# A change to a kernel

A Trainium2 kernel in raw Bass for eight cores. Each change is traced through the code before it is run; then its result is given, and at the end why.

## The inputs

From the reference program:

~~~python
D_MODEL = 1024
BATCH = 16
SEQ = 256
DEPTH = 1
DEC_BATCH = 8
DEC_SEQ = 1024
GRID_W = 64
CHUNK = 64
EPS = 1e-6
N_MOD = 9
D_FF = 2816
GLA_HEADS = 4
GLA_DK = 128
GLA_DV = 256
GLA_LOWRANK = 16
GLA_TAU = 16.0
GLA_QK = GLA_HEADS * GLA_DK
GLA_V = GLA_HEADS * GLA_DV
SSD_HEADS = 16
SSD_HEAD_DIM = 64
SSD_GROUPS = 2
SSD_STATE = 128
SSD_INNER = SSD_HEADS * SSD_HEAD_DIM
SSD_BC = SSD_GROUPS * SSD_STATE
SSD_CONV_DIM = SSD_INNER + 2 * SSD_BC
CONV_K = 3
D_MIX = GLA_V + SSD_INNER
IN_SIZES = (GLA_QK, GLA_QK, GLA_V, GLA_V, GLA_LOWRANK, GLA_LOWRANK,
            SSD_INNER, SSD_CONV_DIM, SSD_HEADS, SSD_HEADS)
N_IN = sum(IN_SIZES)
def setup_inputs(seed: int = 0) -> dict:
    key = jax.random.key(seed)
    ks = jax.random.split(key, 32)
    f32 = jnp.float32
    nrm = lambda k, shape, scale: jax.random.normal(k, shape, f32) * scale
    dt0 = jnp.exp(jax.random.uniform(ks[20], (DEPTH, 2, SSD_HEADS), f32,
                                     math.log(1e-3), math.log(1e-1)))
    return {
        'x_prompt': nrm(ks[0], (BATCH, SEQ, D_MODEL), 1.0),
        'x_sample': nrm(ks[1], (DEC_BATCH, DEC_SEQ, D_MODEL), 1.0),
        'state_gla': nrm(ks[2], (DEC_BATCH, DEPTH, 2, GLA_HEADS, GLA_DK, GLA_DV), 1.0),
        'state_ssd': nrm(ks[3], (DEC_BATCH, DEPTH, 2, SSD_HEADS, SSD_HEAD_DIM, SSD_STATE), 0.1),
        'c': nrm(ks[4], (DEC_BATCH, D_MODEL), 1.0),
        'c_ctx': nrm(ks[5], (D_MODEL,), 1.0),
        'norm_ffn1': 1.0 + nrm(ks[6], (DEPTH, D_MODEL), 0.02),
        'norm_mix': 1.0 + nrm(ks[7], (DEPTH, D_MODEL), 0.02),
        'norm_ffn2': 1.0 + nrm(ks[8], (DEPTH, D_MODEL), 0.02),
        'w_mod': nrm(ks[9], (DEPTH, D_MODEL, N_MOD * D_MODEL), 0.5 * D_MODEL ** -0.5),
        'b_mod': nrm(ks[10], (DEPTH, N_MOD * D_MODEL), 0.02),
        'ffn1_w_in': nrm(ks[11], (DEPTH, D_MODEL, 2 * D_FF), D_MODEL ** -0.5),
        'ffn1_w_out': nrm(ks[12], (DEPTH, D_FF, D_MODEL), D_FF ** -0.5),
        'ffn2_w_in': nrm(ks[13], (DEPTH, D_MODEL, 2 * D_FF), D_MODEL ** -0.5),
        'ffn2_w_out': nrm(ks[14], (DEPTH, D_FF, D_MODEL), D_FF ** -0.5),
        'w_in': nrm(ks[15], (DEPTH, D_MODEL, N_IN), D_MODEL ** -0.5),
        'gla_w_a2': nrm(ks[16], (DEPTH, 2, GLA_LOWRANK, GLA_QK), GLA_LOWRANK ** -0.5),
        'gla_b_a': nrm(ks[17], (DEPTH, 2, GLA_QK), 0.1),
        'gla_norm_w': 1.0 + nrm(ks[18], (DEPTH, GLA_DV), 0.02),
        'conv_w': nrm(ks[19], (DEPTH, CONV_K, CONV_K, SSD_CONV_DIM), 1.0 / CONV_K),
        'conv_b': nrm(ks[21], (DEPTH, SSD_CONV_DIM), 0.02),
        'dt_bias': dt0 + jnp.log(-jnp.expm1(-dt0)),
        'a_log': jnp.log(jax.random.uniform(ks[22], (DEPTH, 2, SSD_HEADS), f32, 1.0, 16.0)),
        'd_skip': 1.0 + nrm(ks[23], (DEPTH, SSD_HEADS), 0.1),
        'ssd_norm_w': 1.0 + nrm(ks[24], (DEPTH, SSD_INNER), 0.02),
        'w_out': nrm(ks[25], (DEPTH, D_MIX, D_MODEL), D_MIX ** -0.5),
        'final_norm': 1.0 + nrm(ks[26], (D_MODEL,), 0.02),
    }
~~~

## The kernel

This version passes the check below. Parts that the changes do not touch are left out, as marked.

~~~python
import contextlib
import numpy as np
import concourse.bass as bass
import concourse.mybir as mybir
from concourse.bass_utils import run_bass_kernel_spmd
F32 = mybir.dt.float32
BF16 = mybir.dt.bfloat16
AF = mybir.ActivationFunctionType
ALU = mybir.AluOpType
D = 1024
TOK = 1536
NCH = 12
# ... lines 13 to 30 left out
    def inc(self, name, *key):
        return self._up(1, name, key)
    def dma(self, name, *key):
        return self._up(16, name, key)
    def at(self, name, *key):
        value = self.table[(name,) + key] if self.table else 1
        return self._sem(name), value
class Banks:
# ... lines 39 to 45 left out
    def take(self, b, kind, *key):
        before = self.last.get(b)
        self.last[b] = (kind,) + key
        self.noted[(kind,) + key] = b
        if before is None:
            return []
        name = self.freed[before[0]]
        sem, value = self.sig.at(name, *before[1:])
        if self.known.get(name, 0) >= value:
            return []
        self.known[name] = value
        return [(sem, value)]
    def ap(self, b):
        return self.ps[:, b * 512:(b + 1) * 512]
    def of(self, kind, *key):
        return self.ap(self.table[(kind,) + key] if self.table else 0)
# ... lines 62 to 64 left out
    def take(self, nelem, dt, align=512):
        self.off = (self.off + align - 1) // align * align
        o = self.base + self.off
        self.off += nelem * _esize(dt)
        assert self.off <= self.size, (self.off, self.size)
        return view(self.sb, o, nelem, dt)
# ... lines 71 to 92 left out
def program(table):
    nc = bass.Bass("TRN2", target_bir_lowering=False)
    def din(name, shape):
        return nc.dram_tensor(name, list(shape), F32, kind="ExternalInput").ap()
    def dout(name, shape):
        return nc.dram_tensor(name, list(shape), F32, kind="ExternalOutput").ap()
# ... lines 99 to 122 left out
    with contextlib.ExitStack() as es:
        sb = es.enter_context(nc.sbuf_tensor("SB", [128, SB_BYTES // 4], F32))
        ps = es.enter_context(nc.psum_tensor("PS", [128, 4096], F32))
        sig = Signals(nc, es, table.get("signals", {}))
        at, inc, dma = sig.at, sig.inc, sig.dma
        banks = Banks(ps, sig, table.get("banks", {}), {
# ... lines 129 to 132 left out
            "rec": "Srec", "str": "Sst", "bb": "eL", "yin": "yadd", "byf": "t1", "byb": "t2",
            "bz": "zs", "yt0": "yT0", "yt1": "yT1", "yo0": "yst0", "yo1": "yst1"})
# ... lines 135 to 150 left out
        for i in range(NSLOT):
            A.off = (A.off + 511) // 512 * 512
            slot_off.append(A.off)
# ... lines 154 to 162 left out
        ARENA = SB_BYTES - arena0
        BC_BYTES = 9 * 512
# ... lines 165 to 181 left out
            def take(self, key, until):
                i = self.turn % NSLOT
                self.turn += 1
                before, self.until[i] = self.until[i], until
                self.noted[key] = i
                return i, ([at(*before)] if before else [])
# ... lines 188 to 193 left out
        MA = Room(sb, arena0, ARENA - BC_BYTES)
# ... lines 195 to 208 left out
        class Mix:
            def __init__(self, w, T0, NT, seqs, v, is2d):
                self.w, self.T0, self.NT, self.seqs, self.v, self.is2d = w, T0, NT, seqs, v, is2d
# ... lines 212 to 214 left out
                self.PADN = 1188 if is2d else 516
                self.taps = [(ky, kx) for ky in range(3) for kx in range(3)] if is2d else [(1, kx) for kx in range(3)]
# ... lines 217 to 219 left out
                MM = Room(sb, o_mm, 20480) if is2d else Room(sb, arena0 + ARENA - BC_BYTES - 20480, 20480)
                MA.size = ARENA - BC_BYTES - (0 if is2d else 20480)
# ... lines 222 to 229 left out
                for b in range(2):
                    MA.off = (MA.off + 511) // 512 * 512
                    o_set.append(MA.off)
                    self.vtok.append(c3(256))
                    self.rs.append(c3(256))
                    self.qi.append([c3(128), c3(128)])
                    self.kit.append([c3(128), c3(128)])
# ... lines 237 to 239 left out
                self.lh = [c4v(MA.take(512, BF16)) for _ in range(3 if is2d else 2)]
                self.ll = [c4v(MA.take(512, BF16)) for _ in range(3 if is2d else 2)]
                if not is2d:
                    self.z_own = MA.take(1024, F32)
                self.Sst_store = [c3(256) for _ in range(2)]
                if is2d:
# ... lines 246 to 249 left out
                else:
                    self.qT, self.kT = [MA.take(512, BF16)], [MA.take(512, BF16)]
                    self.ki = [[c4v(MA.take(512, BF16))] for _ in range(2)]
                    self.Sg = [[MA.take(256, F32) for _ in range(2)] for _ in seqs]
                f3 = lambda n, f: MM.take(n, F32).rearrange("p (c f) -> p c f", f=f)
                self.T_l = [f3(512, 128) for _ in range(2)]
                self.T_Eq = [f3(512, 128) for _ in range(2)]
                self.T_Ek = [f3(512, 128) for _ in range(2)]
                self.comb = [MM.take(NCK * 128, BF16).rearrange("p (c f) -> p c f", f=128) for _ in range(2)]
                self.T_og = [MM.take(512, BF16).rearrange("p (c f) -> p c f", f=256) for _ in range(2)]
                self.T_og.append(cst[:, 384:640].bitcast(BF16).rearrange("p (c f) -> p c f", f=256))
                self.T_gjunk = [MM.take(256, BF16) for _ in range(2)]
                self.ends = [MM.take(4 * NCK, F32, 64).rearrange("p (d c j) -> p d c j", d=2, j=2) for _ in range(2)]
                self.wst = [MM.take(2 * NCK, F32, 64).rearrange("p (d c) -> p d c", d=2) for _ in range(2)]
                self.T_sq = [MM.take(8, F32, 32) for _ in range(4)]
                MA.off = o_set[0]
                self.padv = MA.take(6 * self.PADN, BF16).rearrange("p (j t) -> p j t", j=6)
                assert MA.off <= o_set[1]
                MA.off = o_set[1]
                self.xcBC = MA.take(2 * NT, BF16).rearrange("p (j t) -> p j t", j=2)
                self.x_tok = c3(512)
                self.B_tok = c3(128)
                self.T_junk = MA.take(512, BF16)
                if is2d:
                    self.ssacc = MA.take(2 * NCK, F32, 256)
                assert MA.off <= o_oT
                MA.off = o_oT
                self.yz = [c3(512) for _ in range(2)]
                MA.off = o_front
                self.xcX = MA.take(4 * NT, BF16).rearrange("p (j t) -> p j t", j=4)
                MM.off = 0
                self.Ss = [[MM.take(512, F32) for _ in range(2)] for _ in seqs]
                self.SM = MM.take(2 * 4 * NCK * 8, F32).rearrange("p (d k c h) -> p d k c h", d=2, k=4, c=NCK)
                MM_ph = MM.off
                self.diag = [MM.take(9 * 128, BF16).rearrange("p (t f) -> p t f", t=9) for _ in range(2)]
                MM.off = MM_ph
                self.T_eL = [MM.take(512, F32).rearrange("p (h t) -> p h t", h=4) for _ in range(2)]
                self.T_scr = [MM.take(512, BF16).rearrange("p (h t) -> p h t", h=4) for _ in range(2)]
                self.T_xw = [[MM.take(512, BF16) for _ in range(2)] for _ in seqs]
                if not is2d:
                    self.ssacc = MM.take(2 * NCK, F32, 256)
                MA.off = o_set[0]
                self.Sstore = [c3(512) for _ in range(2)]
# ... lines 293 to 301 stand in the diff
                MA.off = o_set[1]
                self.sst = MA.take(NCK, F32, 256)
                self.rsd = MA.take(NCK, F32, 256)
                self.T_yn = [MA.take(512, BF16) for _ in range(2)]
                if is2d:
                    self.NS = 14
                    self.gate_s = {0: [(0, 0)], 1: [(1, 0)], 2: [(0, 1)], 3: [(1, 1)]}
                    self.qk_s = {0: [("q", 0)], 1: [("k", 0)], 2: [("q", 1)], 3: [("k", 1)]}
                    self.d1_s = {2: [(0, 0)], 3: [(1, 0)], 4: [(0, 1)], 5: [(1, 1)]}
                    self.vr_s = {4: [0], 6: [1], 7: [2], 8: [3], 9: [4], 10: [5], 11: [6], 12: [7]}
                    self.rs_s = {7: [0, 1], 8: [2], 9: [3], 10: [4], 11: [5], 12: [6], 13: [7]}
                    self.kt_s = {8: [0], 9: [1]}
                    self.chain_s = {0: [0, 1], 1: [2, 3], 2: [4, 5], 3: [6, 7]}
                    self.po_s = {4: [0], 5: [1, 2], 6: [3]}
                    self.xc_s = {s: [divmod(s, 2)] for s in range(12)}
                else:
                    self.NS = 8
                    self.gate_s = {0: [(0, 0), (1, 0)]}
                    self.qk_s = {0: [("q", 0)], 1: [("k", 0)]}
                    self.d1_s = {2: [(0, 0), (1, 0)]}
                    self.vr_s = {2: [0], 4: [1], 5: [2], 6: [3]}
                    self.rs_s = {4: [0], 5: [1], 6: [2], 7: [3]}
                    self.kt_s = {5: [0]}
                    self.chain_s = {0: [0], 1: [1]}
                    self.po_s = {2: [0], 3: [1]}
                    self.xc_s = {s: [(s, 0)] for s in range(6)}
                self.units = [(c, d, half) for c in range(NCK) for d in range(2) for half in range(2)]
            def tok(self, tl):
                return slice(self.T0 + tl * 512, self.T0 + (tl + 1) * 512)
            def chunk(self, c):
                return slice(self.T0 + c * 128, self.T0 + (c + 1) * 128)
            def ssd_weights(self, g, j):
                if j < 4:
                    return slots.of(("X", self.w, g), 8, 512)[:, :, j * 128:(j + 1) * 128]
                return slots.of(("BC", self.w, g), 8, 256)[:, :, (j - 4) * 128:(j - 3) * 128]
            def xc(self, j):
                return self.xcX[:, j, :] if j < 4 else self.xcBC[:, j - 4, :]
            def conv_channel(self, g, j):
                return (g * 4 + j) if j < 4 else (8 + g if j == 4 else 10 + g)
            def pad_at(self, j, tl, dy=0, dx=0):
                if self.is2d:
                    pv = self.padv[:, j, :].rearrange("p (r w) -> p r w", r=18)
                    return pv[:, 8 * tl + 1 + dy:8 * tl + 9 + dy, 1 + dx:65 + dx]
                pv = self.padv[:, j, :].rearrange("p (s w) -> p s w", s=2)
                return pv[:, :, 1 + dx:257 + dx]
            def rows(self, a):
                return a.rearrange("p (r w) -> p r w", r=(8 if self.is2d else 2))
# ... lines 349 to 351 left out
            def zs(self, g, c):
                own = self.NCK // 2
                if c >= own:
                    if self.is2d:
                        return hT[:, 2 * (c - own):2 * (c - own) + 2, 0:512].bitcast(F32)
                    z = self.z_own[:, 512 * (c - own):512 * (c - own + 1)]
                elif c > 0:
                    z = self.yz[g][:, 2 * c:2 * c + 2, :].rearrange("p c f -> p (c f)").bitcast(F32)
                else:
                    z = cst[:, 640:1152]
                return z.rearrange("p (j f) -> p j f", j=2)
# ... lines 363 to 372 left out
            def out_slot(self, c):
                return max(4 * c + 3, self.nstep - 1 + 2 * c)
            def carried(self, c):
                return [d for d in (1, 0) if not self.first(d, c)]
            def at_slot(self, ui, after):
                return [c for c in range(self.NCK) if self.out_slot(c) + after == ui]
# ... lines 379 to 383 left out
        f256 = lambda a: a.rearrange("p (c f) -> p c f", f=256)
# ... lines 385 to 394 left out
        def pe_prog(e):
            def begin(kind, *key, bank=None):
                b = banks.next() if bank is None else bank
                for w in banks.take(b, kind, *key):
# ... lines 399 to 419 left out
            def ffn(i):
                for b, jj, t in FF_IN:
# ... lines 422 to 426 left out
                    for kind, c0 in (("g", jj * 128), ("u", 256 + jj * 128)):
                        bk = begin(kind, i, b, jj, t)
                        acc(bk, [(sv[:, k, c0:c0 + 128], hT[:, k, t * 512:(t + 1) * 512]) for k in range(8)]) \
                            .then_inc(*inc("f_" + kind, i, b, jj, t))
# ... lines 431 to 498 left out
            def begin_front(kind, *key):
                return begin(kind, *key, bank=3 + banks.next(5))
            def gla_front(M, h, s):
# ... lines 502 to 509 left out
                for kind, tl in M.qk_s.get(s, ()):
# ... lines 511 to 513 left out
                    c0 = 0 if kind == "q" else 128
                    bk = begin_front(kind, w, h, tl)
                    acc(bk, [(sA[:, k, c0:c0 + 128], hT[:, k, M.tok(tl)]) for k in range(8)]) \
                        .then_inc(*inc("f_" + kind, w, h, tl))
# ... lines 518 to 530 left out
                for c4 in M.kt_s.get(s, ()):
# ... lines 532 to 537 left out
                    for d, kind in ((0, "cF"), (1, "cB")):
                        bk = begin_front(kind, w, h, c4)
# ... lines 540 to 542 left out
                        ins.then_inc(*inc("f_" + kind, w, h, c4))
            def gla_back(M, h, s):
# ... lines 545 to 558 left out
                for c2 in M.po_s.get(s, ()):
                    if c2 == 0:
                        e.wait_ge(*at("Sgst", w, h, nseq - 1, 1, M.nstep - 1))
                    po3 = f256(begin("po", w, h, c2, bank=c2 % 3))
                    for cc in range(2):
                        c = c2 * 2 + cc
                        pairs = [(M.comb[b][:, c, :], M.vtok[b][:, c, :])]
                        for d in range(2):
                            if not M.first(d, c):
                                pairs.append((M.qi[b][d][:, c, :], M.Sst_store[d][:, c, :]))
# ... lines 569 to 593 left out
            def ssd(M, g):
# ... lines 595 to 633 left out
                def st_A(u):
                    c, d, half = u
                    c0 = d * 16 + 8 * g + 4 * half
                    bb = begin("bb", w, g, u, bank=M.units.index(u) % 2)
# ... lines 638 to 645 left out
                def from_states(c):
                    gc = slice(c * 128, (c + 1) * 128)
                    for d in M.carried(c):
                        kind = ("byf", "byb")[d]
                        e.wait_ge(*at("Sst", w, g, d, c))
                        e.matmul(begin(kind, w, g, c, bank=next_misc()), CT[:, gc], M.Sstore[d][:, c, :],
                                 start=True, stop=True).then_inc(*inc("f_" + kind, w, g, c))
# ... lines 653 to 673 left out
                st_A(M.units[0])
                st_A(M.units[1])
                for ui, u in enumerate(M.units):
                    c, d, half = u
                    if ui < M.nstep:
                        states_across(ui)
                        recur(ui)
                    if ui + 2 < len(M.units):
                        st_A(M.units[ui + 2])
                    if ui % 4 == 0:
                        yin = begin("yin", w, g, c, bank=4 + c % 3)
                    e.wait_ge(*at("scr", w, g, u))
                    for h4 in range(4):
                        hh = half * 4 + h4
                        ins = e.matmul(yin[:, hh * 64:(hh + 1) * 64], M.T_scr[ui % 2][:, h4, :],
# ... lines 689 to 698 left out
                    for c_ in M.at_slot(ui, 0):
# ... lines 700 to 767 left out
        def act_prog(e):
# ... lines 769 to 799 left out
            def gla_front(M, h, s):
# ... lines 801 to 810 left out
                for kind, tl in M.qk_s.get(s - 1, ()):
                    e.wait_ge(*at("f_" + kind, w, h, tl))
                    dst, sc = (M.qT, 128.0 ** -0.5) if kind == "q" else (M.kT, 1.0)
                    e.activation(dst[tl], banks.of(kind, w, h, tl), AF.Copy, scale=sc).then_inc(*inc(kind + "T", w, h, tl))
# ... lines 815 to 825 left out
            def gla_back(M, h, s):
# ... lines 827 to 840 left out
                for c2 in M.po_s.get(s - 1, ()):
                    po3, sq = f256(banks.of("po", w, h, c2)), M.T_sq[c2]
# ... lines 843 to 863 left out
                for d in range(2):
                    bk = banks.of("cum", M.w, g, d)
                    e.wait_ge(*at("ncum", M.w, g, d))
                    e.activation(M.SM[:, d, 1], f8(bk[:, 0:n8]), AF.Exp)
                    e.activation(M.SM[:, d, 2], f8(bk[:, n8:2 * n8]), AF.Exp).then_inc(*inc("wend", M.w, g, d))
                    for r in range(2):
                        ins = e.activation(M.SM[64 * r:64 * r + 64, d, 3, :, 0:4],
                                           f8(bk[64 * r:64 * r + 64, 2 * n8:3 * n8])[:, :, r:8:2], AF.Exp)
                    ins.then_inc(*inc("cumS", M.w, g, d))
            def ssd(M, g):
                w, NCK, NTL = M.w, M.NCK, M.NTL
                if g > 0:
                    ssd_cum(M, g)
                    ssd_pad(M, g, [(j, tl) for j in range(6) for tl in range(NTL)])
                for j in range(6):
                    ci = M.conv_channel(g, j)
                    for tl in range(NTL):
                        e.wait_ge(*at("f_cv", w, g, j, tl))
                        e.activation(M.xc(j)[:, tl * 512:(tl + 1) * 512], banks.of("cv", w, g, j, tl), AF.Silu,
                                     bias=colsB[:, 108 + ci:109 + ci]).then_inc(*inc("xc", w, g, j, tl))
                for c in range(NCK):
                    e.wait_ge(*at("f_bz", w, g, c))
                    e.activation(M.zs(g, c), f256(banks.of("bz", w, g, c)), AF.Silu).then_inc(*inc("zs", w, g, c))
                    if c % 2 == 1:
                        e.wait_ge(*at("f_xt1", w, g, c))
                        e.copy(M.x_tok[:, c, :], banks.of("xt1", w, g, c).bitcast(BF16)[:, 0:512]) \
                            .then_inc(*inc("xtok1", w, g, c))
                for c4 in range(NCK // 4):
                    e.wait_ge(*at("f_cb", w, g, c4))
                    e.copy(M.CB[:, c4 * 4:c4 * 4 + 4, :], f128(banks.of("cb", w, g, c4))).then_inc(*inc("CB", w, g, c4))
                def exps(ui, u):
                    c, d, half = u
                    e.wait_ge(*at("f_bb", w, g, u))
                    if ui >= 2:
                        e.wait_ge(*at("scr", w, g, M.units[ui - 2]))
                    for h4 in range(4):
                        hh = half * 4 + h4
                        ins = e.activation(M.T_eL[ui % 2][:, h4, :], banks.of("bb", w, g, u)[:, h4 * 128:(h4 + 1) * 128],
                                           AF.Exp, bias=M.SM[:, d, 0, c, hh:hh + 1])
                    ins.then_inc(*inc("eL", w, g, u))
                def store_states(i):
                    for si, d, c, on in M.steps(i):
# ... lines 906 to 917 stand in the diff
                        o = g * NCK + c
                        e.activation(M.T_junk, M.yz[g][:, c, :], AF.Square, accum_out=M.ssacc[:, o:o + 1]) \
                            .then_inc(*inc("ssq", w, g, c))
            e.wait_ge(*at("cols"))
            e.activation(scT, cols[:, 72:88], AF.Silu).then_inc(*inc("scT"))
            def x_tile(t):
                for c in range(4 * t, 4 * t + 4):
                    e.wait_ge(*at("f_x1", c))
                    e.copy(xT[:, 4:8, c * 128:(c + 1) * 128],
                           banks.of("x1", c).rearrange("p (k t) -> p k t", k=4)).then_inc(*inc("xT1", c))
            x_tile(0)
            norm_squares(0, 0, sq8)
            x_tile(1)
            norm_rstd(0, 0)
            norm_squares(0, 1, sq8)
            x_tile(2)
            norm_rstd(0, 1)
            norm_squares(0, 2, sq8)
            norm_rstd(0, 2)
            e.wait_ge(*at("bcT", 3))
            e.activation(a_bc, a_bc, AF.Exp).then_inc(*inc("aexp"))
            e.wait_ge(*at("derived", 0))
            for t in range(3):
                norm_apply(0, t)
            ffn(0)
            for t in range(3):
                norm_mod(1, t)
            for M in MIX:
                w = M.w
                e.wait_ge(*at("dt_raw", w))
                e.activation(M.dt, M.dt, AF.Exp).then_inc(*inc("dt_e", w))
                e.wait_ge(*at("dt_e", w))
                e.activation(M.dt, M.dt, AF.Ln, bias=1.0).then_inc(*inc("dt", w))
                e.wait_ge(*at("dtmax", w))
                e.activation(M.dta, M.dta, AF.Ln).then_inc(*inc("lndt", w))
                for h in range(5):
                    if h == 4:
                        ssd_cum(M, 0)
                    for s in range(M.NS + 1):
                        if h > 0:
                            gla_back(M, h - 1, s)
                        if h < 4:
                            gla_front(M, h, s)
# ... lines 961 to 998 left out
        def dve_prog(e):
            def mod_add(hb):
                e.wait_ge(*at("f_mod", hb))
                e.tensor_tensor(modT[:, hb * 4:hb * 4 + 4, :],
                                banks.of("mod", hb)[:, 0:8].rearrange("p (j v) -> p j v", v=2),
                                cols[:, hb * 4:hb * 4 + 4].unsqueeze(2).to_broadcast([128, 4, 2]), ALU.add) \
                    .then_inc(*inc("modT", hb))
            def mod_derived(i, hb):
                e.wait_ge(*at("modT", hb))
                nw = cols[:, 88 + 8 * i:96 + 8 * i].unsqueeze(2).to_broadcast([128, 8, 2])
                e.scalar_tensor_tensor(sclT[:, i], modT[:, (3 * i + 1) * 8:(3 * i + 2) * 8, :], 1.0, nw, ALU.add, ALU.mult) \
                    .then_inc(*inc("derived", i))
            def mod_gate(i, hb):
                e.wait_ge(*at("modT", hb))
                e.tensor_scalar(gatT[:, i], modT[:, (3 * i + 2) * 8:(3 * i + 3) * 8, :], 0.5 if i != 1 else 1.0, None,
                                ALU.mult).then_inc(*inc("gate", i))
            def norm_scale(i, t):
                e.wait_ge(*at("rstd", i, t))
                for k in range(8):
# ... lines 1018 to 1020 left out
                    e.tensor_tensor(tmp_of(i, n), xT[:, k, t * 512:(t + 1) * 512], rstd_of(i, t), ALU.mult) \
                        .then_inc(*inc("tm", i, t, k))
            def residual(key, i, m, v, t0, t):
                xs = xT[:, m, t0 + t * 512:t0 + (t + 1) * 512]
                e.wait_ge(*at("f_o", *key))
                e.scalar_tensor_tensor(xs, banks.of("o", *key), gatT[:, i, m, v:v + 1], xs, ALU.mult, ALU.add) \
                    .then_inc(*inc("xres", *key))
            def ffn(i):
                for n, (b, jj, t) in enumerate(FF_IN):
                    e.wait_ge(*at("sgt", i, b, jj, t))
                    e.wait_ge(*at("f_u", i, b, jj, t))
                    e.tensor_tensor(actT[:, 2 * b + jj, t * 512:(t + 1) * 512], tmp[n % 3],
                                    banks.of("u", i, b, jj, t), ALU.mult).then_inc(*inc("actT", i, b, jj, t))
# ... lines 1034 to 1074 left out
            def gla_front(M, h, s):
# ... lines 1076 to 1089 left out
                for d, c4 in M.d1_s.get(s - 1, ()):
# ... lines 1091 to 1097 left out
                    e.tensor_tensor(qi[d][:, cs, :], qT, Eq, ALU.mult).then_inc(*inc("qi0", w, h, d, c4))
                    e.wait_ge(*at("Ek", w, h, d, c4))
                    e.tensor_tensor(ki, kT, Ek, ALU.mult).then_inc(*inc("ki0", w, h, d, c4))
# ... lines 1101 to 1104 left out
                    if c4 == NC4 - 1:
                        NCK = M.NCK
                        e.wait_ge(*at("ki", w, h, d, c4))
                        if d == 0:
                            e.tensor_tensor(wst[:, 0, 1:NCK], ends[:, 0, 1:NCK, 0], ends[:, 0, 0:NCK - 1, 1], ALU.mult) \
                                .then_inc(*inc("wst", w, h, d))
                        else:
                            e.tensor_tensor(wst[:, 1, 0:NCK - 1], ends[:, 1, 0:NCK - 1, 1], ends[:, 1, 1:NCK, 0], ALU.mult) \
                                .then_inc(*inc("wst", w, h, d))
                for c4 in M.kt_s.get(s - 1, ()):
# ... lines 1115 to 1120 left out
                    e.tensor_tensor(comb[:, cs, :], f128(banks.of("cF", w, h, c4)),
                                    tri2b.unsqueeze(1).to_broadcast([128, 4, 128]), ALU.mult).then_inc(*inc("cF", w, h, c4))
# ... lines 1123 to 1126 left out
            def gla_back(M, h, s):
                w, b = M.w, h % 2
                for i in M.chain_s.get(s, ()):
                    for si, d, c, on in M.steps(i):
# ... lines 1131 to 1139 left out
                        else:
                            scale = M.egref(M.ends[b], d, c) if i == 0 else M.wst[b][:, d, c:c + 1]
                            e.wait_ge(*at("Sgst", w, h, si, d, i))
                            e.scalar_tensor_tensor(S, S, scale, kv, ALU.mult, ALU.add).then_inc(*inc("Sg", w, h, si, d, i))
                        if i == M.nstep - 1 and M.seqs[si][2] is not None:
                            e.wait_ge(*at("Sg", w, h, si, d, i))
                            e.tensor_scalar(S, S, M.dlast(M.ends[b], d, c), None, ALU.mult).then_inc(*inc("Sfin", w, h, si, d))
                for c2 in M.po_s.get(s - 2, ()):
                    po3, sq = f256(banks.of("po", w, h, c2)), M.T_sq[c2]
# ... lines 1149 to 1153 left out
                    for cc in range(2):
                        ins = e.scalar_tensor_tensor(M.T_og[c2 % 3][:, cc, :], po3[:, cc, :], sq[:, 4 + cc:5 + cc],
                                                     M.rs[b][:, c2 * 2 + cc, :], ALU.mult, ALU.mult)
                    ins.then_inc(*inc("og", w, h, c2))
            def ssd_border(M, g):
                if M.is2d:
# ... lines 1160 to 1165 left out
            def ssd_diag(M, g, j):
# ... lines 1167 to 1170 left out
                e.tensor_tensor(M.diag[j % 2][:, 0:nt, :], identB.unsqueeze(1).to_broadcast([128, nt, 128]),
                                colsB[:, o:o + (nt - 1) * 12 + 1:12].unsqueeze(2).to_broadcast([128, nt, 128]), ALU.mult) \
                    .then_inc(*inc("diag", M.w, g, j))
            def ssd_cum(M, g):
                n8 = M.NCK * 8
                for d in range(2):
# ... lines 1177 to 1179 left out
                    e.scalar_tensor_tensor(M.SM[:, d, 0], f8(banks.of("cum", M.w, g, d)[:, 0:n8]), -1.0, M.dta[:, :, cl],
                                           ALU.mult, ALU.add).then_inc(*inc("ncum", M.w, g, d))
                    e.wait_ge(*at("wend", M.w, g, d))
                    e.tensor_tensor(M.SM[:, d, 2], M.SM[:, d, 2], M.dt[:, :, cl], ALU.mult).then_inc(*inc("wdt", M.w, g, d))
            def ssd(M, g):
                w, NCK, NTL = M.w, M.NCK, M.NTL
                if g > 0:
                    ssd_cum(M, g)
                    e.wait_ge(*at("ssq", w, g - 1, NCK - 1))
                    ssd_border(M, g)
                    ssd_diag(M, g, 0)
                    ssd_diag(M, g, 1)
                for j in range(2, 6):
                    ssd_diag(M, g, j)
                for c in range(0, NCK, 2):
                    e.wait_ge(*at("f_xt0", w, g, c))
                    e.tensor_copy(M.x_tok[:, c, :], banks.of("xt0", w, g, c).bitcast(BF16)[:, 0:512]) \
                        .then_inc(*inc("xtok0", w, g, c))
                for c4 in range(NCK // 4):
                    e.wait_ge(*at("f_bt", w, g, c4))
                    e.tensor_copy(M.B_tok[:, c4 * 4:c4 * 4 + 4, :],
                                  f128(banks.of("bt", w, g, c4).bitcast(BF16)[:, 0:512])).then_inc(*inc("btok", w, g, c4))
                e.tensor_tensor(M.dskD[:, 0], identB.unsqueeze(1).to_broadcast([128, 4, 128]),
                                dskH[:, 4 * g:4 * g + 4].unsqueeze(2).to_broadcast([128, 4, 128]), ALU.mult)
                e.tensor_tensor(M.dskD[:, 1], identB.unsqueeze(1).to_broadcast([128, 4, 128]),
                                dskL[:, 4 * g:4 * g + 4].unsqueeze(2).to_broadcast([128, 4, 128]), ALU.mult) \
                    .then_inc(*inc("dskD", w, g))
                for si, (cs, init, oidx) in enumerate(M.seqs):
                    for d in range(2):
                        if init == "zero":
                            if g > 0:
                                e.wait_ge(*at("nss", w, g - 1, len(M.seqs) - 1, 1, 3))
                            e.memset(M.Ss[si][d], 0.0).then_inc(*inc("Szero", w, g, si, d))
                def recur(i):
                    for si, d, c, on in M.steps(i):
                        if on:
                            if M.first(d, c):
                                e.wait_ge(*at("Szero", w, g, si, d))
                            else:
                                e.wait_ge(*at("f_str", w, g, d, c))
                            e.wait_ge(*at("f_rec", w, g, si, d, i))
                            for q in range(4):
                                S = M.Ss[si][d][:, q * 128:(q + 1) * 128]
                                ins = e.scalar_tensor_tensor(S, S, M.SM[:, d, 3, c, q:q + 1],
                                                             banks.of("rec", w, g, si, d, i)[:, q * 128:(q + 1) * 128],
                                                             ALU.mult, ALU.add)
# ... lines 1226 to 1234 stand in the diff
                    e.wait_ge(*at(("t1", "t2")[d], w, g, c))
# ... lines 1236 to 1243 stand in the diff
                    e.wait_ge(*at("zs", w, g, c))
                    e.tensor_tensor(f256(M.yz[g][:, c, :]), f256(t), M.zs(g, c), ALU.mult).then_inc(*inc("yz", w, g, c))
                e.wait_ge(*at("wdt", w, g, 1))
                e.wait_ge(*at("xtok0", w, g, NCK - 2))
                e.wait_ge(*at("cumS", w, g, 1))
                e.wait_ge(*at("xtok1", w, g, NCK - 1))
                for ui in range(len(M.units) + 4):
                    if ui < len(M.units):
                        u = M.units[ui]
                        c, d, half = u
                        if ui % 16 == 0:
                            e.wait_ge(*at("CB", w, g, c // 4))
                        e.wait_ge(*at("eL", w, g, u))
                        if ui >= 2:
                            e.wait_ge(*at("f_scr", w, g, M.units[ui - 2]))
                        e.tensor_tensor(M.T_scr[ui % 2], M.T_eL[ui % 2], M.CB[:, c, :].unsqueeze(1).to_broadcast([128, 4, 128]),
                                        ALU.mult).then_inc(*inc("scr", w, g, u))
                    if ui < M.nstep:
# ... lines 1262 to 1269 stand in the diff
                e.tensor_tensor(M.sst, M.ssacc[:, 0:NCK], M.ssacc[:, NCK:2 * NCK], ALU.add).then_inc(*inc("sst", w))
                e.wait_ge(*at("rsd", w))
                for c in range(NCK):
                    for g in range(2):
                        if c > 0:
                            e.wait_ge(*at("f_yt%d" % g, w, c - 1))
                        e.scalar_tensor_tensor(M.T_yn[g], M.yz[g][:, c, :], M.rsd[:, c:c + 1],
                                               snw_bc[:, g * 512:(g + 1) * 512], ALU.mult, ALU.mult).then_inc(*inc("yn", w, c, g))
                        if g == 0:
                            e.wait_ge(*at("f_yt0", w, c))
                            e.tensor_copy(M.yT[:, 0:4, c * 128:(c + 1) * 128],
                                          banks.of("yt0", w, c).bitcast(BF16)[:, 0:512].rearrange("p (j t) -> p j t", j=4)) \
                                .then_inc(*inc("yT0", w, c))
                if w == 1:
                    norm_scale(2, 0)
                outproj_ssd(M)
            e.wait_ge(*at("consts", 2))
            e.tensor_copy(cstb, cst)
            e.wait_ge(*at("f_rt"))
            bk = banks.of("rt")
            e.tensor_copy(cols[:, 0:120], bk[:, 0:120])
            e.tensor_copy(cols[:, 120:240], bk[:, 128:248]).then_inc(*inc("cols"))
            e.wait_ge(*at("cols"))
            def x_tile(t):
                for c in range(4 * t, 4 * t + 4):
                    e.wait_ge(*at("f_x0", c))
                    e.tensor_copy(xT[:, 0:4, c * 128:(c + 1) * 128],
                                  banks.of("x0", c).rearrange("p (k t) -> p k t", k=4)).then_inc(*inc("xT0", c))
            for n, (lo, hi) in enumerate(((0, 256), (256, 768), (768, 1280), (1280, 1360))):
                e.wait_ge(*at("f_row", n))
                dst = gnw_bc if n == 0 else bcT[:, lo - 256:hi - 256]
                e.tensor_copy(dst, banks.of("row", n)[:, 0:hi - lo]).then_inc(*inc("bcT", n))
            e.wait_ge(*at("bcT", 3))
            for r in range(2):
                ins = e.tensor_copy(dskF[64 * r:64 * r + 64, :], dsk_bc[64 * r:64 * r + 64, r:16:2])
            ins.then_inc(*inc("dsk", 0))
            e.wait_ge(*at("dsk", 0))
            e.tensor_copy(dskH, dskF).then_inc(*inc("dsk", 1))
            e.wait_ge(*at("dsk", 1))
            e.tensor_tensor(dskL, dskF, dskH, ALU.subtract).then_inc(*inc("dsk", 2))
            x_tile(0)
            x_tile(1)
# ... lines 1312 to 1314 left out
            e.tensor_scalar(a_bc, a_bc, -1.0, None, ALU.mult).then_inc(*inc("a_bc"))
# ... lines 1316 to 1323 left out
            for M in MIX:
# ... lines 1325 to 1336 left out
                e.tensor_tensor(M.dt, banks.of("dtp", w)[:, 0:NCK * 32].rearrange("p (c h) -> p c h", h=32), c32(dtb_bc),
                                ALU.add).then_inc(*inc("dt_raw", w))
                e.wait_ge(*at("dt", w))
                e.tensor_tensor(M.dta, M.dt, c32(a_bc), ALU.mult).then_inc(*inc("dta", w))
# ... lines 1341 to 1348 left out
                        ssd_cum(M, 0)
                        ssd_border(M, 0)
                    for s in range(M.NS + 1):
                        if h > 0:
                            gla_back(M, h - 1, s)
                        if h < 4:
                            gla_front(M, h, s)
                e.wait_ge(*at("f_ot", w, 3, NCK // 2 - 1))
                ssd_diag(M, 0, 0)
                ssd_diag(M, 0, 1)
                outproj_gla(M)
                for g in range(2):
                    ssd(M, g)
                ssd_out(M)
            norm_scale(2, 2)
            ffn(2)
            final_stage(2)
        def pool_prog(e):
            def load(key, k, pieces, until):
                i, waits = slots.take(key, until)
                for w in waits:
                    e.wait_ge(*w)
                ncol = sum(p.shape[1] for p in pieces)
                sv = view(sb, slot_off[i], k * ncol, BF16).rearrange("p (k c) -> p k c", k=k)
                o = 0
                for p in pieces:
                    n = p.shape[1]
                    e.dma_start(out=sv[:, :, o:o + n], in_=p.rearrange("(k p) c -> p k c", p=128)) \
                        .then_inc(*dma("slot%d" % i, key))
                    o += n
            def mod(hb):
                load(("mod", hb), 8, [w_mod[:, hb * 512:(hb + 1) * 512]], ("f_mod", hb))
            def ffn(i):
                wi, wo = f_in[i], f_out[i]
                for b in range(11):
                    load(("in", i, b), 8, [wi[:, b * 256:(b + 1) * 256], wi[:, DFF + b * 256:DFF + (b + 1) * 256]],
                         ("f_u", i, b, 1, 2))
                    if mod_after_in(i, b):
                        mod(mod_after_in(i, b))
                for m in range(8):
                    load(("out", i, m), 22, [wo[:, m * 128:(m + 1) * 128]], ("f_o", i, m, 2))
                    if mod_after_out(i, m):
# ... lines 1391 to 1396 stand in the diff
                            if i > 0:
                                e.wait_ge(*at("f_rec", w, g, si, d, i - 1))
                            e.tensor_tensor(v3(M.T_xw[si][d]), v3(M.x_tok[:, c, :]), bc3(M.SM[:, d, 2, c, :]), ALU.mult) \
                                .then_inc(*inc("xw", w, g, si, d, i))
                e.wait_ge(*at("wdt", w, g, 1))
                e.wait_ge(*at("xtok0", w, g, NCK - 2))
                e.wait_ge(*at("xtok1", w, g, NCK - 1))
# ... lines 1404 to 1409 stand in the diff
                    load(("wo", M.w, part, blk), nk, [w_out[row0:row0 + nk * 128, blk * ncol:(blk + 1) * ncol]],
                         ("f_o", 1, M.w, part, (blk + 1) * (ncol // 128) - 1, M.NTL - 1))
            def gate_weight(M, h):
                for c4 in range(M.NCK // 4):
                    e.wait_ge(*at("rs", M.w, h, c4 * 4 + 3))
                    r4 = M.rs[h % 2][:, c4 * 4:c4 * 4 + 4, :]
                    ins = e.tensor_tensor(r4, r4, gnw_bc.unsqueeze(1).to_broadcast([128, 4, 256]), ALU.mult)
                ins.then_inc(*inc("rsw", M.w, h))
            for hb in range(4):
                mod(hb)
            e.wait_ge(*at("bcT", 3))
            e.wait_ge(*at("bcT", 0))
            for d in range(2):
                e.dma_start(out=wa2[32 * d:32 * d + 16, :], in_=w_a2[d]).then_inc(*dma("wa2", 2 * d))
                e.dma_start(out=wa2[32 * d + 16:32 * d + 17, :], in_=b_a[d:d + 1, :]).then_inc(*dma("wa2", 2 * d + 1))
            ffn(0)
            for M in MIX:
                w, NCK, NTL = M.w, M.NCK, M.NTL
                load(("lr", w), 8, [w_in[:, 3072:3104], w_in[:, 5664:5696]], ("f_dtp", w))
                def ssd_loads(g):
                    load(("X", w, g), 8, [w_in[:, 4128 + g * 512:4128 + (g + 1) * 512]], ("f_xc", w, g, 3, NTL - 1))
                    load(("BC", w, g), 8, [w_in[:, 5152 + g * 128:5152 + (g + 1) * 128],
                                           w_in[:, 5408 + g * 128:5408 + (g + 1) * 128]], ("f_xc", w, g, 5, NTL - 1))
                def gla_loads(h):
                    load(("A", w, h), 8, [w_in[:, h * 128:(h + 1) * 128], w_in[:, 512 + h * 128:512 + (h + 1) * 128]],
                         ("f_k", w, h, NTL - 1))
                    load(("B", w, h), 8, [w_in[:, 1024 + h * 256:1024 + (h + 1) * 256],
                                          w_in[:, 2048 + h * 256:2048 + (h + 1) * 256]], ("f_vr", w, h, NCK - 1))
                gla_loads(0)
                gla_loads(1)
                for h in range(4):
                    gate_weight(M, h)
                    if h < 2:
                        gla_loads(h + 2)
                    elif h == 2:
                        ssd_loads(0)
                    else:
                        wout(M, 0, 0, 8)
                for g in range(2):
                    if g == 1:
                        ssd_loads(1)
                    load(("Z", w, g), 8, [w_in[:, 3104 + g * 512:3104 + (g + 1) * 512]], ("f_bz", w, g, NCK - 1))
# ... lines 1452 to 1455 left out
        def sp_prog(e):
# ... lines 1457 to 1463 left out
            for M in MIX:
                w = M.w
                for h in range(4):
                    for si, (cs, init, oidx) in enumerate(M.seqs):
                        for d in range(2):
                            if init == "load":
                                e.wait_ge(*(at("Sgst", w, h - 1, si, 1, M.nstep - 1) if h else at("yz", 0, 1, 0)))
# ... lines 1471 to 1511 left out
def make_in_maps(inputs):
# ... lines 1513 to 1530 left out
    for i in range(8):
# ... lines 1532 to 1547 left out
        maps.append(m)
# ... lines 1549 to 1569 left out
~~~

## The check

Each version is built for the chip and then run in the instruction-level simulator with its race detector on. The run must end, and the outputs must be finite and agree with the reference within bounds. A version can fail by a data race, a semaphore race, a deadlock, NaN or inf, wrong values, a read of memory that it has not written, or a refusal by the build. The simulator fills memory that was never written with NaN and refuses most reads of bytes that still belong to an earlier tile.

## Change 1, to the kernel above

~~~diff
--- before.py
+++ after.py
@@ -293,9 +293,10 @@
                 assert MA.off <= o_set[1]
                 MA.off = o_front + 8 * 1024
                 self.CB = c3(128, F32)
-                self.T_t1 = MA.take(512, F32)
                 spare = MM if is2d else MA
+                self.T_t1 = [MA.take(512, F32)]
                 self.T_t2 = spare.take(512, F32)
+                self.T_t1.append(spare.take(512, F32))
                 self.dskD = spare.take(2 * 4 * 128, BF16).rearrange("p (n j f) -> p n j f", n=2, j=4)
                 MA.off = o_set[0]
                 self.yT = MA.take(8 * NT, BF16).rearrange("p (j t) -> p j t", j=8)
@@ -906,12 +907,12 @@
                         if i > 0 or M.seqs[si][1] == "load":
                             e.wait_ge(*at("f_str", w, g, d, c))
                             e.copy(M.Sstore[d][:, c, :], banks.of("str", w, g, d, c)).then_inc(*inc("Sst", w, g, d, c))
-                for ui in range(len(M.units) + 4):
+                for ui in range(len(M.units) + 5):
                     if ui < len(M.units):
                         exps(ui, M.units[ui])
                     if ui < M.nstep:
                         store_states(ui)
-                    for c in M.at_slot(ui, 4):
+                    for c in M.at_slot(ui, 5):
                         e.wait_ge(*at("yz", w, g, c))
                         if c > 0:
                             e.wait_ge(*at("ssq", w, g, c - 1))
@@ -1226,9 +1227,15 @@
                             ins.then_inc(*inc("Srec", w, g, si, d, i))
                 def combine(c):
                     for d in M.carried(c):
-                        out, kind = ((M.T_t1, "byf"), (M.T_t2, "byb"))[d]
-                        if c > 0:
-                            e.wait_ge(*at("yz", w, g, c - 1))
+                        kind = ("byf", "byb")[d]
+                        if len(M.carried(c)) > 1 and d == 1:
+                            out = M.T_t2
+                            if c > 0:
+                                e.wait_ge(*at("tsum", w, g, c - 1))
+                        else:
+                            out = M.T_t1[c % 2]
+                            if c > 1:
+                                e.wait_ge(*at("yz", w, g, c - 2))
                         e.wait_ge(*at("f_" + kind, w, g, c))
                         e.tensor_tensor(v3(out), v3(banks.of(kind, w, g, c)), bc3(M.SM[:, d, 1, c, :]), ALU.mult) \
                             .then_inc(*inc(("t1", "t2")[d], w, g, c))
@@ -1236,8 +1243,10 @@
                     e.wait_ge(*at("f_scr", w, g, (c, 1, 1)))
                     e.tensor_tensor(out, out, banks.of("yin", w, g, c), ALU.add).then_inc(*inc("yadd", w, g, c))
                 def gated(c):
-                    t = (M.T_t1, M.T_t2)[M.carried(c)[-1]]
+                    t = M.T_t1[c % 2]
                     e.wait_ge(*at("yadd", w, g, c))
+                    if c == NCK - 1:
+                        e.wait_ge(*at("yz", w, g, c - 1))
                     if len(M.carried(c)) > 1:
                         e.tensor_tensor(t, t, M.T_t2, ALU.add).then_inc(*inc("tsum", w, g, c))
                         e.wait_ge(*at("tsum", w, g, c))
@@ -1262,8 +1271,8 @@
                         recur(ui)
                     for c in M.at_slot(ui, 1):
                         combine(c)
-                    for c in M.at_slot(ui, 2):
-                        gated(c)
+                    if ui == M.out_slot(NCK - 1) + 2:
+                        gated(NCK - 1)
             def ssd_out(M):
                 w, NCK = M.w, M.NCK
                 e.wait_ge(*at("ssq", w, 1, NCK - 1))
@@ -1391,6 +1400,15 @@
                         mod(mod_after_out(i, m))
             def ssd(M, g):
                 w, NCK = M.w, M.NCK
+                def gated(c):
+                    t = M.T_t1[c % 2]
+                    e.wait_ge(*at("yadd", w, g, c))
+                    if c == 0:
+                        e.wait_ge(*at("zs", w, g, NCK - 1))
+                    if len(M.carried(c)) > 1:
+                        e.tensor_tensor(t, t, M.T_t2, ALU.add).then_inc(*inc("tsum", w, g, c))
+                        e.wait_ge(*at("tsum", w, g, c))
+                    e.tensor_tensor(f256(M.yz[g][:, c, :]), f256(t), M.zs(g, c), ALU.mult).then_inc(*inc("yz", w, g, c))
                 def weighted_x(i):
                     for si, d, c, on in M.steps(i):
                         if on:
@@ -1404,6 +1422,8 @@
                 e.wait_ge(*at("btok", w, g, NCK // 4 - 1))
                 for i in range(M.nstep):
                     weighted_x(i)
+                for c in range(NCK - 1):
+                    gated(c)
             def wout(M, part, row0, nk):
                 ncol = 512 if nk > 2 else 1024
                 for blk in range(1024 // ncol):
~~~

### Trace

1. The diff, hunk by hunk.
   - Allocation: `T_t1` becomes two [128,512] fp32 tiles. The second comes from `spare` (MM if 2-D, else MA), and `dskD` moves 2048 bytes up.
   - ACT `ssd`: the Square moves from `at_slot(ui, 4)` to `at_slot(ui, 5)`, and the loop is one trip longer.
   - DVE `combine`: new choice of `out`, with waits on `tsum` c-1 or `yz` c-2.
   - DVE `gated`: `t = M.T_t1[c % 2]`, plus a wait on `yz` c-1 for the last chunk.
   - DVE loop: only `gated(NCK - 1)` stays.
   - Pool `ssd`: a new `gated(c)` incrementing `tsum` and `yz`, run for `range(NCK - 1)` after all `weighted_x`.

2. Space in MM for the 2-D pass (NCK 8, one sequence).
   - `Ss` 2 x 2048 = 4096, `SM` 2·4·8·8·4 = 2048, total 6144.
   - `T_eL` 4096 gives 10240, `T_scr` 2048 gives 12288, `T_xw` 2048 gives 14336.
   - `T_t2` gives 16384, the new `T_t1[1]` 18432, and `dskD` 2·4·128·2 = 2048 gives 20480.
   - MM is `Room(..., 20480)` and the assert is `self.off <= self.size`. It fits exactly.

3. For the 1-D pass MA takes CB 2048, three 2048-byte T tiles and `dskD` 2048 from `o_front + 8192`, ending at +18432. Does `dskD` now cover something live? If `o_front` is directly before `lh`, then `lh`, `ll` and `z_own` fill 8192 bytes, `Sst_store` 4096, `qT`/`kT` 2048 and `ki` 2048. `dskD` at +16384 would then land on `Sg`, whose final state may still be leaving by DMA. The offsets and the SP store lines are left out, so this stays a possibility.

4. Engine legality of the moved work. Pool's `gated` reads `T_t1`, `T_t2`, `zs` and writes `yz`, all in SBUF. The PSUM reads (`byf`, `byb`, `yin`) stay in DVE's `combine`. The Trainium skill's page "PSUM — Partial Sum Buffer" says GpSimd cannot touch PSUM; nothing here asks it to.

5. Data order in `combine` and `gated`.
   - 2-D, taking both directions carried, as loaded initial states suggest (`first` is left out): `T_t2` is rewritten after `tsum` c-1, and `T_t1[c % 2]` after `yz` c-2.
   - 1-D (two chunks per sequence, zero start): each chunk carries one direction, so only `T_t1` is used and `tsum` is never requested.
   - Pool waits for `zs` NCK-1 at c = 0, covering every `zs` because ACT writes them in order. DVE's last `gated` inherits that through `yz` c-1.
   - Across g, `combine(0)` and `combine(1)` have no `yz` wait, but for g > 0 DVE first waits for `ssq` of the previous group's chunk NCK-1, which ACT raises only after its wait for that chunk's `yz`. That access is ordered.

6. One Pool neighbour: 1-D `gated(2)` writes `yz` row 2, which holds part of `zs(1)` (rows 2 and 3) read by `gated(1)`. Both run on Pool, and both touch the same partition from the same Q7 core. The skill's page "GPSIMD Engine Reference" has a core start the next instruction after finishing its share of the last, so this same-partition overwrite is ordered.

7. Loop trips.
   - 1-D: nstep 2, `out_slot` 3, 7, 11, 15. DVE's last `gated` runs at ui 17 of 20 trips, and ACT's last Square at 20 of 21.
   - 2-D: `out_slot(7)` = 31, so `gated` is at 33 and the Square at 36 of `range(37)`. Every chunk is visited.
   - Pool's `gated(0)` comes after `weighted_x(nstep-1)`, which needs earlier `f_rec` only. Program order alone closes no cycle.

8. The semaphore values. `at` returns `self._sem(name), value`: one semaphore per name, and a number fetched from a table by name and key. `inc` calls `self._up(1, name, key)` with no engine argument. Before, `yz` and `tsum` were raised by DVE alone. Now Pool raises `yz` for c = 0..NCK-2 and DVE raises it for NCK-1. What number does each key hold?

9. The body of `_up` is left out. What is printed: `pe_prog`, `act_prog`, `dve_prog`, `pool_prog` are ordinary functions, each tracing one engine's whole program, and no line interleaves them. Neither `_up` nor `at` is given an execution order or an engine. Elsewhere the printed work split between engines carries a name per engine: `xT0`/`xT1`, `xtok0`/`xtok1`, `yT0` for DVE's half. These lines fit a running count per name, in tracing order.

10. With that count and DVE traced before Pool, DVE holds four `yz` increments: (0,0,3)=1, (0,1,3)=2, (1,0,7)=3, (1,1,7)=4. Pool then has (0,0,0)=5, (0,0,1)=6, (0,0,2)=7 and so on.
    - First trips, w = 0, g = 0: Pool runs `gated(0)` and `gated(1)`, leaving `yz` at 2.
    - ACT's slot for c = 0 (ui 8) asks for `yz(0,0,0)` >= 5.
    - DVE's `combine(2)` at ui 12 asks for `yz(0,0,0)` >= 5 as well. It never produces `yadd` 2, so Pool stops at `gated(2)`.
    - `yz` stays at 2. DVE, Pool and ACT wait for ever.

11. Does tracing Pool first rescue it? Pool would hold 1..3 for (0,0), 4..6 for (0,1), then seven each, 20 in all, and DVE would begin at 21. `combine(2)` passes on 1, and `gated(3)` passes on 3 and raises `yz` to 4. ACT then waits for `yz(0,0,3)` >= 21 before its Square. The Square never runs, and DVE and ACT for g = 1 need `ssq` and `zs` from ACT. It hangs too.

12. Could the added `e.wait_ge(*at("yz", w, g, c - 1))` close the question? It orders the two engines' increments in time, but the waits get the increments they name only when the numbers follow that time order (1,2,3 Pool, 4 DVE, 5 Pool). A per-name count over separately traced engines does not give that sequence. `tsum` in the 2-D pass has the same shape but is reached later.

13. Weighing. Space, loop bounds, operand legality and data waits of the new code hold. Sharing `yz` between Pool and DVE gives thresholds the semaphore cannot reach, whichever engine is traced first, and it stops the first SSD group on every schedule. The possible `dskD` overlap would be a race, but it rests on unseen offsets. The reservation is the unseen body of `_up`. The forecast is a hang at `yz`.

Verdict before the run: it deadlocks (chance of passing: 24 in 100).

### Result

The version failed with a data race.

~~~text
RaceCondition: Single-core race (core 0)
WRITE(SB) without proper synchronization with prior op READ(SB) that updates s_nsg to 208, but this WRITE only waited on s_nsg >= 192. The prior op is SDMA packets on HWDGE queue of SP (qSPDynamicHW) engines 0,1,2,3,4,5,6,7,8,9,10,11,12,13,14,15 (#32 on engine 0).
Prior Instruction I-16545 :  SP DMACopy out=[dt.float32@nsg_set+98304:[[256, 128], [1, 256]]] in=[dt.float32@SB_set+45312:[[52736, 128], [1, 256]]] queue=qSPDynamicHW mode=Copy oob_is_err=True cce_op=AluOpType.bypass single_packet=False ant_dge_precooked=True  update:S[s_nsg]+=16
Current Instruction I-14017 : DVE TensorTensor out=[dt.bfloat16@SB_set+90624:[[105472, 128], [1, 512]]] in=[dt.bfloat16@SB_set+39680:[[105472, 128], [0, 4], [1, 128]], dt.bfloat16@SB_set+105392:[[105472, 128], [1, 4], [0, 128]]] op=AluOpType.mult 
~~~

## Trying a fix

Step 3 of the trace raised this overlap. SP's `s_nsg` 208 is the thirteenth 16-count, likely head 3, sequence 0, direction 0; DVE had waited for 192. SP's 45312 x 4 and DVE's 90624 x 2 both give byte 181248, so `dskD` covers `Sg[0][0]`. Steps 10 and 11's shared `yz` needs mending too.

~~~diff
--- before.py
+++ after.py
@@ -297,5 +297,5 @@
                 self.T_t1 = [MA.take(512, F32)]
                 self.T_t2 = spare.take(512, F32)
-                self.T_t1.append(spare.take(512, F32))
+                self.T_t1.append(spare.take(512, F32) if is2d else self.T_t2)
                 self.dskD = spare.take(2 * 4 * 128, BF16).rearrange("p (n j f) -> p n j f", n=2, j=4)
                 MA.off = o_set[0]
@@ -1243,14 +1243,4 @@
                     e.wait_ge(*at("f_scr", w, g, (c, 1, 1)))
                     e.tensor_tensor(out, out, banks.of("yin", w, g, c), ALU.add).then_inc(*inc("yadd", w, g, c))
-                def gated(c):
-                    t = M.T_t1[c % 2]
-                    e.wait_ge(*at("yadd", w, g, c))
-                    if c == NCK - 1:
-                        e.wait_ge(*at("yz", w, g, c - 1))
-                    if len(M.carried(c)) > 1:
-                        e.tensor_tensor(t, t, M.T_t2, ALU.add).then_inc(*inc("tsum", w, g, c))
-                        e.wait_ge(*at("tsum", w, g, c))
-                    e.wait_ge(*at("zs", w, g, c))
-                    e.tensor_tensor(f256(M.yz[g][:, c, :]), f256(t), M.zs(g, c), ALU.mult).then_inc(*inc("yz", w, g, c))
                 e.wait_ge(*at("wdt", w, g, 1))
                 e.wait_ge(*at("xtok0", w, g, NCK - 2))
@@ -1272,6 +1262,4 @@
                     for c in M.at_slot(ui, 1):
                         combine(c)
-                    if ui == M.out_slot(NCK - 1) + 2:
-                        gated(NCK - 1)
             def ssd_out(M):
                 w, NCK = M.w, M.NCK
@@ -1423,5 +1411,5 @@
                 for i in range(M.nstep):
                     weighted_x(i)
-                for c in range(NCK - 1):
+                for c in range(NCK):
                     gated(c)
             def wout(M, part, row0, nk):
~~~

In 1-D `T_t2` has no use of its own, so the second `T_t1` tile can share it and `dskD` returns 2048 bytes down, below `Sg`. The 2-D room still ends at 20480. Pool now gates every chunk, so `yz` and `tsum` have one producer, and the `ssq` waits order the next group's writes. What remains is a left-out line that relied on DVE raising `yz`, or on Pool moving on sooner. Chance of passing: 77 in 100.

The patched version failed with a data race.

~~~text
RaceCondition: Single-core race (core 0)
WRITE(SB) without proper synchronization with prior op READ(SB) which is Pool instruction #98, but this WRITE is only synchronized with Pool instructions through #97.
Prior Instruction I-16216 :  PL TensorTensor out=[dt.bfloat16@SB_set+78848:[[105472, 128], [1, 512]]] in=[dt.float32@SB_set+44288:[[52736, 128], [1, 512]], dt.float32@SB_set+39680:[[52736, 128], [1, 512]]] op=AluOpType.mult  update:S[s_yz]++1
Current Instruction I-16218 :  PL TensorTensor out=[dt.bfloat16@SB_set+79360:[[105472, 128], [1, 512]]] in=[dt.float32@SB_set+43776:[[52736, 128], [1, 512]], dt.float32@SB_set+42240:[[52736, 128], [1, 512]]] op=AluOpType.mult  update:S[s_yz]++1
~~~

### A second try, on top of the first

The first try's cause held: SP's read against `dskD` is gone, and the run got past it into the gating. What now shows is a Pool neighbour. The prior I-16216 is `gated(1)`: its second input, fp32 offset 39680, is byte 158720, the `zs` view of rows 2 and 3. The current I-16218 is `gated(2)`, writing bf16 offset 79360, the same byte, row 2. In 1-D no `tsum` wait stands between them, and Pool is synchronized only through #97 while the read is #98. Step 6 of the trace took same-core order as enough; the check does not. The change's move to Pool set it off. A wait on `yz` c-1 supplies the order. In 2-D, rows 2 to 7 alias likewise, so every chunk after the first takes it.

~~~diff
--- before.py
+++ after.py
@@ -1394,4 +1394,6 @@
                     if c == 0:
                         e.wait_ge(*at("zs", w, g, NCK - 1))
+                    else:
+                        e.wait_ge(*at("yz", w, g, c - 1))
                     if len(M.carried(c)) > 1:
                         e.tensor_tensor(t, t, M.T_t2, ALU.add).then_inc(*inc("tsum", w, g, c))
~~~

Pool itself raised `yz` c-1 just before, so the wait is always met and closes no cycle. It orders `gated(1)`'s read before `gated(2)`'s write, and every later write onto a `zs` row. Pool is the only producer of `yz` now, so the number is reachable. The remaining risk is an ordering that left-out lines in the second pass drew from DVE's old `yz`. Chance of passing: 80 in 100.

The patched version passed the check.

The run bears out both reported causes; the patched version was not run on a chip. Sharing the tile cures the overlap. The `yz` wait supplies the order that the check asks for, but it is more than needed: one at c = 2 covers rows 2 and 3 in 1-D, and in 2-D the `tsum` waits, if both directions are carried, already order them. For these two Pool accesses the wait answers the check alone, since both touch the same partitions through the same cores. The patch gives up DVE's last gating. No run tested that hunk alone, so the `yz` hang is unproven.

## Why change 1 failed

The rule, from the message: a DMA's source may be rewritten by a compute instruction only when that write is ordered after that DMA's full completion. In the passing kernel the address protected this: `dskD` sat at +14336, over `ki`. Sharing `T_t2` restores that, and is sound because a 1-D chunk carries one direction.

The second fault's rule, from the check: program order on Pool does not order one instruction's read before a later one's write; a wait or an explicit drain must. Before the change `gated` ran on DVE, and the waits in `combine` on `yz` c-1 gave that order.

On a chip nothing orders the store and the `dskD` write, so a late store would send wrong state; much DVE work lies between, so it is unlikely (not run). The two Pool accesses touch the same partitions through the same cores, which the skill's GPSIMD page has finish one share before the next.

The trace in hindsight. Step 3 found the overlap, then let it go: "The offsets and the SP store lines are left out, so this stays a possibility." The base could be checked from printed lines. `xcX` at `o_front` takes 4096 bytes in 1-D, `z_own` stays live through `zs`, and CB begins at `o_front + 8 * 1024`; that fits `lh` starting at `o_front`. The printed DVE `ssd` has no wait on the store before `dskD`.

Step 6 saw the Pool neighbour and called it ordered; the check asked for a wait.

Step 13 also ranked wrongly. Its line "Space, loop bounds, operand legality and data waits of the new code hold" was false for the 1-D pass as to space and data waits. `dskD` is written before the first `combine`, so the race precedes any stop at `yz`, even on the trace's own account.

Steps 9 to 11 built a numbering on an unprinted `_up`; "on every schedule" was too strong. The runs neither confirm nor refute that hang, since the first try already removed the sharing.

To carry over. When a buffer is added to a hand-overlaid SBUF region, recompute the byte range of every later `take` and compare it with the earlier owner's last reader, stores by DMA included. If the new range covers a DMA source, look for a wait on that DMA's full count before the first write. When work moves to another engine, list the waits that ordered it on the old one and look for each on the new one.
